# A change to a kernel

A Trainium2 kernel in raw Bass. Each change is traced through the code before it is run; then its result is given, and at the end why.

## The inputs

From the reference program:

~~~python
D_MODEL = 1024
BATCH = 1
SEQ = 256
DEPTH = 1
MEM_LEN = 256
EPS = 1e-6
DA_HEADS = 4
DA_QK_DIM = 64
DA_V_DIM = 2 * DA_QK_DIM
DA_WIDTH = DA_HEADS * DA_V_DIM
QK_WIDTH = DA_HEADS * 2 * DA_QK_DIM
POOL_WINDOWS = (2, 4, 8, 16)
POOL_GROUPS = len(POOL_WINDOWS)
POOL_WIDTH = D_MODEL - DA_WIDTH
POOL_GROUP_DIM = POOL_WIDTH // POOL_GROUPS
MIX_WIDTH = DA_WIDTH + POOL_WIDTH
IN_WIDTH = 2 * QK_WIDTH + DA_WIDTH + POOL_WIDTH
ROPE_THETA = 500000.0
ROPE_DIM = DA_QK_DIM // 4
BLOCK_Q = 128
X_HEADS = 4
X_HEAD_DIM = D_MODEL // X_HEADS
D_FF = -(-(8 * D_MODEL) // (3 * 256)) * 256
DEPTH_2 = 2
CHUNK = 64
N_MEM = 256
HEAD_DIM = 64
MIX_WIDTH_2 = (D_MODEL * 3) // 4
N_MIX_HEADS = MIX_WIDTH_2 // HEAD_DIM
MEM_WIDTH = D_MODEL - MIX_WIDTH_2
N_MEM_HEADS = MEM_WIDTH // HEAD_DIM
D_FF_2 = 2816
DECAY_LORA = 64
AAA_LORA = 64
GATE_LORA = 128
Q_BLOCK = 128
N_MIXERS = 2
N_RWKV = (DEPTH_2 + 1) // 2
N_SB = DEPTH_2 // 2
ALPHA = (2 * DEPTH_2) ** 0.25
LN_EPS = 1e-5
def setup_inputs(seed=0):
    out = dict(first_inputs(seed))
    for name, value in second_inputs(seed + 1).items():
        if name != "x":
            out[name + "_2"] = value
    return out
def setup_inputs(seed=0):
    import zlib
    import numpy as np
    out = dict(_drawn_inputs(seed))
    spreads = {}
    factors = {'lambda_k1': 3.031,
     'lambda_q2': 3.196,
     'g_subln': 4.406,
     'g_mix_post': 3.342,
     'g_x_pre': 3.855,
     'g_mem': 2.754,
     'g_x_post': 4.129,
     'g_ffn_pre': 3.661,
     'g_ffn_post': 5.366,
     'rwkv_w_up_2': 8.0,
     'rwkv_k_k_2': 2.899,
     'rwkv_lnx_g_2': 8.0,
     'rwkv_lnx_b_2': 8.0}
    for name, (base, spread) in spreads.items():
        noise = np.random.default_rng([zlib.crc32(name.encode()), seed]).standard_normal(out[name].shape)
        drawn = base * np.exp(spread * noise) if base else spread * noise
        out[name] = __import__('jax').numpy.asarray(drawn.astype(out[name].dtype))
    for name, factor in factors.items():
        out[name] = (out[name] * factor).astype(out[name].dtype)
    return out
~~~

## The kernel

This version passes the check below. Parts that the changes do not touch are left out, as marked.

~~~python
import math
from contextlib import ExitStack
import numpy as np
import concourse.bass as bass
from concourse import mybir
F32 = mybir.dt.float32
F32R = mybir.dt.float32r
I32 = mybir.dt.int32
ALU = mybir.AluOpType
ACT = mybir.ActivationFunctionType
AX = mybir.AxisListType
P = 128
T = 256
D = 1024
FF = 2816
NF = FF // P
LAM0 = 0.8 - 0.6 * math.exp(0.0)
EPS = 1e-6
LN_EPS = 1e-5
LNX_EPS = 64e-5
ALPHA = 4.0 ** 0.25
C7 = 768
NEG = -3.0e38
DEC = -math.exp(-0.5)
NR, NH = 4, 6
TAIL = 3
UW = 1024
K_ID, K_AM, K_SU, K_IU, K_M1, K_SL, K_LV = 0, 128, 512, 640, 768, 896, 1024
K_ONE, K_SEL2, K_FREQ, K_BO, K_SELH = 1408, 1536, 1538, 1546, 1674
NCST = K_SELH + C7
RW = [(2304, 256), (768, 512), (1280, 256), (0, 512), (512, 256), (1536, 512), (2048, 256), (2560, 256)]
LATE = [6, 7, 0, 1, 2, 3, 4, 5]
# ... lines 33 to 45 stand in the diff
    def new(self, *names):
        self.n += 1
        for name in names:
            assert self.value.setdefault(name, self.n) == self.n, name
        return self.sem
    def by(self, *name):
        return (self.sem, self.value[name]) if self.written else (self.sem, 1)
class Dry:
    def then_inc(self, sem, n):
        return self
    def __getattr__(self, name):
        return lambda *a, **k: self
def cols(w, k0, nk, n0, n):
    return w[k0 * P:(k0 + nk) * P, n0:n0 + n].rearrange("(k p) n -> p k n", p=P)
def chunk(name, w, n0, n, nk=8):
    per = UW // n
    return [((name, n0), cols(w, k, per, n0, n), per, n) for k in range(0, nk, per)]
def ffn_units(nm, g, u, d):
    up = [chunk(nm + "g", g, n, min(512, FF - n)) + chunk(nm + "u", u, n, min(512, FF - n)) for n in range(0, FF, 512)]
    return sum(up, []) + chunk(nm + "d", d, 0, D, NF)
def weight_units(I):
    plan = []
    for n in range(4):
        plan += chunk("w_in", I["w_in"], 512 * n, 512)
    for n in range(3):
# ... lines 71 to 91 left out
def build_program(nc, I, cst_in, band_in, out):
    es = ExitStack()
    with es:
        sem = lambda n: es.enter_context(nc.semaphore(n))
        sb = lambda n, s, d=F32: es.enter_context(nc.sbuf_tensor(n, s, d))
        pe_done, act_done, dve_done, pool_done = (Steps(sem(n)) for n in ("pe_done", "act_done", "dve_done", "pool_done"))
# ... lines 98 to 114 left out
        xf = nc.alloc_sbuf_tensor_at("xf", [P, 2, 2048], F32, offset=at)
# ... lines 116 to 118 left out
        junk = sb("junk", [P, D])
# ... lines 120 to 125 left out
        def lay(offset, *specs):
            made = []
            for name, shape, *dtype in specs:
                made.append(nc.alloc_sbuf_tensor_at(name, shape, dtype[0] if dtype else F32, offset=offset))
                offset += -(-4 * math.prod(shape[1:]) // 64) * 64
            return (*made, offset)
# ... lines 132 to 134 left out
        xn, v_sb, u_sb, band, wpool, lam_in, rope, pT, _ = lay(
            inner, ("xn", [P, 2, D]), ("v_sb", [P, 2, 512]), ("u_sb", [P, 2, 512]), ("band", [P, 8 * T]),
            ("wpool", [P, 4, P]), ("lam_in", [P, 4, 64]), ("rope", [P, 16 * 16]), ("aT", [P, 4, 3, P]))
        xn2, pbx, pTx, m2, _ = lay(inner, ("xn2", [P, 2, D]), ("pbx", [P, 4, 2, T]), ("pTx", [P, 2, 2, T]),
                                   ("m2", [P, 2, D]))
        qk, xqT = tmp, qkT
        ffn_tiles = []
        for f in range(5):
            hb, hh, hl, _ = lay(above if f < 2 else base, (f"fhb{f}", [P, 2, 2, 512]), (f"fhh{f}", [P, NF, T], F32R),
                                (f"fhl{f}", [P, NF, T], F32R))
            ffn_tiles.append((hb, hh, hl))
        (Rr, Kk, Vv, KK, AA, BV, Vtm, mqT, mo, DD, gup, zsc, i24, iT, at1) = lay(
            base, *((f"r{n}", [P, 6, T]) for n in ("R", "K", "V", "KK", "AA", "BV")), ("rVtm", [P, 2, C7]),
            ("rmq", [P, 2, T]), ("rmo", [P, 2, T]), ("rDD", [P, 2, T]), ("rgup", [P, C7]), ("rzsc", [P, 6]),
            ("ri24", [P, 24]), ("riT", [12, T]))
        ga, at2 = lay(at1, ("rga", [P, 3080]))
        gb2, at3 = lay(at2, ("rgb2", [P, 3072]))
        gc, _ = lay(at3, ("rgc", [P, 3840]))
        six = lambda a: a.rearrange("p (c t) -> p c t", t=T)
        LD, w1, w2 = six(ga[:, 0:1536]), six(gb2[:, 0:1536]), six(gb2[:, 1536:3072])
        zs = ga[:, 1536:1536 + 6 * (T + 1)].rearrange("p (s k t) -> p s k t", s=3, k=2)
        wab = gc[:, 0:C7]
        rpb = gc[:, 768:2816].rearrange("p (h b t) -> p h b t", h=4, b=2)
        rpT = gc[:, 2816:3840].rearrange("p (h b t) -> p h b t", h=2, b=2)
        XI = ga[:, 0:3072].rearrange("p (m t) -> p m t", t=P)
        XIg = lambda g: XI[:, 4 * g:4 * g + 4, :]
        AP = xf[:, :, :].rearrange("p a n -> p (a n)")[:, 0:3072].rearrange("p (m t) -> p m t", t=P)
# ... lines 162 to 169 stand in the diff
        MR = [a.rearrange("p (m t) -> p m t", t=P) for a in
              (gc[:, 0:1536], gb[:, :, :].rearrange("p a n -> p (a n)")[:, 0:1536])]
        BM = [a.rearrange("p (m t) -> p m t", t=2 * P) for a in
              (gb2[:, :], xf[:, :, :].rearrange("p a n -> p (a n)")[:, 0:3072])]
        khT, nbT, Xs = gc[:, 1536:2304], gc[:, 2304:3072], gc[:, 3072:3840]
        Us = [xf[:, 1, 1024:1024 + C7], ga[:, 0:C7]]
        Z0 = junk[:, 0:C7].rearrange("p (c d) -> p c d", d=P)
        sqs = ga[:, C7:2 * C7]
        oc = Vv[:, :, :].rearrange("p c t -> p (c t)").rearrange("p (b n) -> p b n", b=2)
        ryh = nc.alloc_sbuf_tensor_at("ryh", [P, 6, T], F32R, offset=at1)
        ryl = nc.alloc_sbuf_tensor_at("ryl", [P, 6, T], F32R, offset=at2)
        rym = nc.alloc_sbuf_tensor_at("rym", [P, 4, T], F32R, offset=at3 + 4 * 1536)
        NS, FIRST = 8, 5
        byh, byl, qT, kT, smq, smo, vt, m3, m3n, sa, sw, spb, spT, _ = lay(
            base, ("byh", [P, 8, T], F32R), ("byl", [P, 8, T], F32R), ("bqT", [P, 6, T]), ("bkT", [P, 6, T]),
            ("bmq", [P, 2, T]), ("bmo", [P, 2, T]), ("bvt", [P, 2, C7]), ("bm3", [P, 384]), ("bm3n", [P, 384]),
            ("bsa", [P, NS, 384]), ("bsw", [P, NS, 384]), ("bpbm", [P, 4, 2, T]), ("bpTm", [P, 2, 2, T]))
        ident = cst[:, K_ID:K_ID + P]
        C = lambda k, n, p=P: cst[0:p, k:k + n]
        M_ = lambda k, n=P: C(k, n).bitcast(I32)
        hf = [slice(k * T, k * T + T) for k in range(2)]
        hs = [slice(nh * 512, nh * 512 + 512) for nh in range(2)]
        rows = [slice(rb * P, rb * P + P) for rb in range(2)]
        pair = lambda b: ps[b][:, :].rearrange("p (k t) -> p k t", k=2)
        four = lambda b: ps[b][:, :].rearrange("p (k t) -> p k t", k=4)
# ... lines 195 to 206 left out
        for i, (key, *_) in enumerate(plan):
            UNITS.setdefault(key, []).append(i)
        after = lambda name, n0, j=-1: UNITS[name, n0][j] + NH + 1
# ... lines 210 to 217 left out
        NORMS = {"f1": (7, 0.5, "rw"), "wo0": (9, 1.0, "g2"), "f2": (11, 0.5, "g3"), "f3": (13, 0.5, "sb"),
# ... lines 219 to 228 left out
        half_q = lambda mq: (lambda h, tb: [(mq[64 * (h % 2):64 * (h % 2) + 64, h // 2, rows[tb]],
                                             mk2[64 * (h % 2):64 * (h % 2) + 64, h // 2, :])])
        wide_v = lambda h: [lambda mb, j=j: vx[:, mb, (2 * h + j) * P:(2 * h + j + 1) * P] for j in range(2)]
        half_v = lambda h: [lambda mb: mv2[:, mb, (h // 2) * P:(h // 2) * P + P]]
        MEMS = {"x": (256 ** -0.5, wide_q, wide_v, pbx, pTx, (4, 5), (4, 5), (2, 3)),
                "r": (0.125, half_q(mqT), half_v, rpb, rpT, (6, 7), (6, 4), (7, 5)),
                "s": (0.125, half_q(smq), half_v, spb, spT, (6, 7), (0, 1), (0, 1))}
        mem_st = lambda h, k: st[:, 128 + 8 * h + k:130 + 8 * h + k]
        KEYS = (slice(0, P), slice(P, 3 * P))
        pbuf = qk[:, 0:2, :].rearrange("p b d -> p (b d)")[:, 0:1536].rearrange("p (s m k) -> p s m k", s=2, m=2)
        sc8 = 64 ** -0.5
        da_banks = lambda h: (4, 5) if h % 2 == 0 else (6, 7)
        da_st = lambda h, k, i, m=0, n=2: st[:, 72 + 16 * (h % 2) + 4 * k + 2 * i + m:72 + 16 * (h % 2) + 4 * k + 2 * i + m + n]
        pooled_T = xn[:, :, :].rearrange("p b d -> p (b d)")[:, 0:1024].rearrange("p (g t) -> p g t", g=4)
        bandv = band[:, :].rearrange("p (s g t) -> p s g t", s=2, g=4)
        dan = u_sb
        H = lambda h, ck: (slice(64 * (h % 2), 64 * (h % 2) + 64), h // 2, rows[ck])
        cut_ = lambda a, bl, w: a.rearrange("p (n two b) -> p n two b", two=2, b=bl)[:, :, w, :]
        NB = (4, 2)
        heads = lambda q: range(8 * q, 8 * q + 2 * NB[q])
        hcol = lambda h: slice(64 * (h % 8), 64 * (h % 8) + 64)
        wide = lambda a, q: a[:, 512 * q:512 * q + P * NB[q]]
        hd = lambda a: a.rearrange("p (h d) -> p h d", d=64)
        z_slot = {j: k % 3 for k, j in enumerate((18, 6, 8, 10, 0, 2, 4, 12, 14, 16))}
        z_before = {10: 18, 0: 6, 2: 8, 4: 10, 12: 0, 14: 2, 16: 4}
# ... lines 254 to 260 stand in the diff
                sp.dma_start(raw[:, i % NR, :].rearrange("p (k n) -> p k n", k=nk), src).then_inc(raw_in[i % NR], 16)
            x_rows = I["x"][0].rearrange("(b p) d -> p b d", p=P)
            sp.dma_start(x[:, 0, :], x_rows[:, 0, :]).then_inc(x_in[0], 16)
            sp.dma_start(cst[:, 0:P], cst_in[:, 0:P]).then_inc(id_in, 16)
            load(0)
            sp.dma_start(x[:, 1, :], x_rows[:, 1, :]).then_inc(x_in[1], 16)
            for i in range(1, NR):
                load(i)
            for i in range(NR, NU):
                sp.wait_ge(*dve_done.by("lo", i - NR))
                load(i)
            for rb in range(2):
                sp.wait_ge(*dve_done.by("norm", "f4", rb, 1))
                sp.dma_start(out[0, rows[rb], :], x[:, rb, :]).then_inc(x_out, 16)
            sp.wait_ge(x_out, 32)
        def pool_program(pool):
            def gain(n, *free):
                if free:
                    pool.wait_ge(*free)
                pool.dma_start(gain_at(n), GAINS[n].partition_broadcast(P)).then_inc(gain_in[n % 2], 16)
            def power(key, var, rs):
                pool.wait_ge(*dve_done.by("ms", *key))
                pool.tensor_tensor(rs, var, mhalf[:, 0:var.free_size()], ALU.pow).then_inc(pool_done.new(("rs", *key)), 1)
            def row_power(key, rb):
                power((key, rb), st[:, rb:rb + 1], st[:, 2 + rb:3 + rb])
            def sum_power(key, rb):
# ... lines 287 to 300 left out
            for name, n in VROWS:
# ... lines 302 to 304 left out
                elif len(src.shape) == 2:
                    src = src.rearrange("a d -> (a d)")
                pool.dma_start(vrow[vplace[name]:vplace[name] + n, :], src.rearrange("(r p) -> r p", p=P)).then_inc(vec_in, 16)
            for j, name in enumerate(("lambda_q1", "lambda_q2", "lambda_k1", "lambda_k2")):
# ... lines 309 to 316 left out
                power(("dan", i), st[:, 104 + 4 * i:108 + 4 * i], st[:, 112 + 4 * i:116 + 4 * i])
            gain(2, *dve_done.by("xn", "in", 1))
            gain(3, *dve_done.by("xn", "mem", 1))
            sum_power("mix", 0)
            sum_power("mix", 1)
            row_power("q", 0)
            row_power("q", 1)
            pool.wait_ge(*pe_done.by("dn", "mix", 1))
            pool.dma_start(m2[:, :, :], I["mem_2"][0].rearrange("(b p) d -> p b d", p=P)).then_inc(mem_in, 16)
            gain(4, *dve_done.by("scaled", "mix", 1))
            gain(5, *dve_done.by("xn", "q", 1))
            sum_power("xo", 0)
            row_power("g0", 0)
            sum_power("xo", 1)
            row_power("g0", 1)
            gain(6, *dve_done.by("scaled", "xo", 1))
            sum_power("f0", 0)
            sum_power("f0", 1)
            gain(7, *dve_done.by("xn", "g0", 1))
            gain(8, *dve_done.by("scaled", "f0", 1))
            scale_x("g1")
            var_power("f1", 0)
            var_power("f1", 1)
            pool.wait_ge(*dve_done.by("T", "rw", 1, 1))
            pool.dma_start(wab[0:64, :], I["rwkv_w_up_2"][0]).then_inc(lora_in, 16)
# ... lines 342 to 347 stand in the diff
            scale_x("rw")
            f3 = lambda a: a.rearrange("p c t -> p (c t)").rearrange("p (n t) -> p n t", t=P)
            pool.wait_ge(*dve_done.by("scan", 5))
            pool.tensor_tensor(f3(w2), f3(w1), f3(w1)[:, :, 63:64].to_broadcast([P, 12, P]),
                               ALU.subtract).then_inc(pool_done.new(("lr",)), 1)
            pool.wait_ge(*pool_done.by("lr"))
            pool.tensor_tensor(LD, w2, LD, ALU.subtract).then_inc(pool_done.new(("lp",)), 1)
            pool.wait_ge(*dve_done.by("zt", 10))
            pool.tensor_tensor(KK[:, :, :], Kk[:, :, :], VB("rwkv_k_k_2"), ALU.mult).then_inc(pool_done.new(("kk",)), 1)
            for j in (12, 14, 16):
                s, dst = z_slot[j], z_tile(j)
                mu = V("rwkv_mu_2", j, 2).unsqueeze(2).to_broadcast([P, 2, T])
                pool.wait_ge(*act_done.by("z", j))
                pool.tensor_tensor(dst, zs[:, s, :, 0:T], zs[:, s, :, 1:T + 1], ALU.subtract).then_inc(pool_done.new(("zd", j)), 1)
                pool.wait_ge(*pool_done.by("zd", j))
                pool.tensor_tensor(dst, dst, mu, ALU.mult).then_inc(pool_done.new(("zm", j)), 1)
                pool.wait_ge(*pool_done.by("zm", j))
                pool.tensor_tensor(dst, dst, zs[:, s, :, 1:T + 1], ALU.add).then_inc(pool_done.new(("zt", j)), 1)
            pool.wait_ge(*dve_done.by("kp"))
            pool.wait_ge(*pool_done.by("zt", 16))
            pool.memset(XI, 0.0).then_inc(pool_done.new(("xi0",)), 1)
            pool.wait_ge(*dve_done.by("k1"))
            pool.tensor_tensor(BV[:, :, :], Rr[:, :, :], VB("rwkv_r_k_2"), ALU.mult).then_inc(pool_done.new(("rk",)), 1)
            pool.wait_ge(*pool_done.by("rk"))
            pool.tensor_tensor(BV[:, :, :], BV[:, :, :], Kk[:, :, :], ALU.mult).then_inc(pool_done.new(("bonus",)), 1)
            pool.wait_ge(*dve_done.by("kh"))
# ... lines 374 to 376 left out
            for q in range(3):
                pool.wait_ge(*dve_done.by("bv", q))
# ... lines 379 to 382 left out
            pool.wait_ge(*pe_done.by("inv", NI - 1))
# ... lines 384 to 386 left out
            for ck in range(2):
                for q in range(2):
                    n = 2 * NB[q]
# ... lines 390 to 439 left out
        def act_program(act):
# ... lines 441 to 454 left out
            def turn(name, rb):
                _, hi, _, banks = TURNS[name]
                for g in range(2):
                    act.wait_ge(*pe_done.by("turned", name, rb, g))
# ... lines 459 to 478 left out
            def turned_p(key, h):
                _, _, _, _, pT_, _, banks, _ = MEMS[key]
                act.wait_ge(*pe_done.by("pT", key, h))
                copy(pT_[:, h % 2, :, :], pair(banks[h % len(banks)]), "pT", key, h)
# ... lines 483 to 563 left out
            def turn_a(h):
                act.wait_ge(*pe_done.by("aT", h))
                copy(pT[:, h, :, :], ps[4 + h][:, 0:384].rearrange("p (k t) -> p k t", k=3), "aT", h)
# ... lines 567 to 685 left out
            def f_a(q):
                act.wait_ge(*pe_done.by("fa", q))
                for k in range(2):
                    c = 2 * q + k
                    fn(AA[:, c, :], ps[6 + q % 2][:, hf[k]], ACT.Sigmoid, "a", c, bias=V("rwkv_a0_2", c))
# ... lines 691 to 740 left out
            def turned(name, q, bank, n, dst):
                act.wait_ge(*pe_done.by(name, q))
                copy(dst[:, 512 * q:512 * q + n * P], ps[bank][:, 0:n * P], name, q)
            def x_start(q):
                act.wait_ge(*pe_done.by("x", 0, q))
                copy(wide(Xs, q), ps[6 + q][:, 0:P * NB[q]], "x", 0, q)
            def u_of(ck, q):
                act.wait_ge(*pe_done.by("u", ck, q))
                copy(wide(Us[ck], q), ps[(2 if ck else 6) + q][:, 0:P * NB[q]], "u", ck, q)
            act.wait_ge(*dve_done.by("gram", 2, 1))
            for i in range(4):
                copy(by_row[strip[i], 0:C7].rearrange("p (m t) -> p m t", t=32), AP[strip[i], :, strip[i]], "by_row", i)
            one("r", 0)
            one("r", 1)
            for q in range(2):
                turned("v_t0", q, 2 + q, NB[q], Vtm[:, 0, :])
            one("r", 2)
            one("r", 3)
            for q in range(2):
                turned("v_t1", q, 2 + q, NB[q], Vtm[:, 1, :])
            for h in (0, 2):
                turned_p("r", h)
                turned_p("r", h + 1)
                two("r", h)
                two("r", h + 1)
            act.wait_ge(*pool_done.by("xi0"))
# ... lines 767 to 782 stand in the diff
            act.wait_ge(*pe_done.by("zst", 1))
            copy(rym[:, 0:2, :], mo[:, :, :], "rym")
            hi_to(after("wo0", 0, 0))
            for q in range(2):
                act.wait_ge(*pe_done.by("x", 1, q))
                copy(wide(Xs, q), ps[2 + q][:, 0:P * NB[q]], "x", 1, q)
            u_of(1, 0)
            u_of(1, 1)
            for ck in range(2):
                for q in range(2):
                    act.wait_ge(*dve_done.by("yc", ck, q))
                    fn(hd(wide(sqs, q)), hd(wide(oc[:, ck, :], q)), ACT.Square, "y2", ck, q)
            hi_to(after("wo0", 0, 1))
            for q in range(3):
                act.wait_ge(*dve_done.by("gated", q))
                copy(ryh[:, 2 * q:2 * q + 2, :], Kk[:, 2 * q:2 * q + 2, :], "ryh", q)
            hi_to(after("wo0", 0, 4))
            turn("g2", 0)
            more()
            turn("g2", 1)
            ffn(2, -4)
            turn("g3", 0)
            more()
            turn("g3", 1)
            ffn(3, -4)
# ... lines 808 to 908 left out
        def dve_program(dve):
# ... lines 910 to 918 left out
            def tt(o, a, b, op, *label):
                dve.tensor_tensor(o, a, b, op).then_inc(dve_done.new(label), 1)
# ... lines 921 to 926 left out
            def lower(lo, src, hi, *label):
                tt(lo, src, hi.bitcast(F32), ALU.subtract, *label)
# ... lines 929 to 942 left out
            def sum_mean(name, rb):
                a, m = 8 + 2 * rb, st[:, 12 + rb:13 + rb]
                dve.wait_ge(*act_done.by("sq", name, rb, 1))
                tt(m, st[:, a:a + 1], st[:, a + 1:a + 2], ALU.add, "sum", name, rb)
# ... lines 947 to 954 left out
            def add(name, rb, src):
                for nh in range(2):
                    dve.wait_ge(*dve_done.by("scaled" if nh else "scaling", name, rb))
                    tt(x[:, rb, hs[nh]], x[:, rb, hs[nh]], src[:, rb, hs[nh]], ALU.add, "added", name, rb, nh)
            def ln_add(name, alpha):
                n, scale_, to = NORMS[name]
                def sum_in(rb, nh):
                    stt(x[:, rb, hs[nh]], ps[DN[rb][nh]][:, :], scale_, x[:, rb, hs[nh]], ALU.mult, ALU.add, "sum", name, rb, nh)
                def norm(rb):
# ... lines 964 to 977 left out
                    for nh, s in enumerate(hs):
# ... lines 979 to 988 left out
                if to:
                    turn_half(to, 0, 0)
                sum_in(1, 1)
                if to:
                    turn_half(to, 0, 1)
                norm(1)
                more()
                if to:
                    turn(to, 1)
            def ffn(f, last):
                hb, hh, hl = ffn_tiles[f]
                lo_to(after(f"f{f}u", 0))
                for rb in range(2):
# ... lines 1002 to 1004 left out
                    tt(h, h, ps[6 + rb][:, :], ALU.mult, "mul", f, 0, rb)
                for c in range(1, 6):
# ... lines 1007 to 1012 left out
                    for q in range(wide_of(c)):
# ... lines 1014 to 1016 left out
                        tt(h, h, ps[2 + q][:, :], ALU.mult, "mul", f, c, q)
# ... lines 1018 to 1052 left out
            tt(lam_in[:, 0:2, :], lam_in[:, 0:2, :], lam_in[:, 2:4, :], ALU.mult, "lam_mul")
# ... lines 1054 to 1059 left out
            tt(R3(0), st[:, 68:70].unsqueeze(2).to_broadcast([P, 2, 8]), C(K_FREQ, 8).unsqueeze(1).to_broadcast([P, 2, 8]),
# ... lines 1061 to 1067 left out
            for k, c in enumerate((c1, c2, 2 * math.pi - c1 - c2)):
# ... lines 1069 to 1079 left out
            tt(nlam, st[:, 65:66], st[:, 64:65], ALU.subtract, "lam_diff")
# ... lines 1081 to 1083 left out
            for rb in range(2):
# ... lines 1085 to 1088 left out
                tt(w4[0], t1, cs, ALU.mult, "rope0", rb)
                tt(w4[1], t2, sn, ALU.mult, "rope1", rb)
                tt(w4[2], t2, cs, ALU.mult, "rope2", rb)
                tt(w4[3], t1, sn, ALU.mult, "rope3", rb)
                dve.wait_ge(*dve_done.by("rope3", rb))
                tt(t1, w4[0], w4[1], ALU.subtract, "rope4", rb)
                tt(t2, w4[2], w4[3], ALU.add, "rope", rb)
# ... lines 1096 to 1099 left out
            def scores(h):
                s = h % 2
                for m in range(2):
                    dve.wait_ge(*pe_done.by("sc", h, m))
                    tt(pbuf[:, s, m, :], ps[da_banks(h)[m]][:, 0:384], C(K_AM, 384), ALU.add, "masked", h, m)
# ... lines 1105 to 1113 left out
                tt(o2, o2, nlam.to_broadcast([P, 2]), ALU.mult, "sc_lam", h)
# ... lines 1115 to 1136 left out
            for i in range(2):
# ... lines 1138 to 1143 left out
                tt(dan[:, i, :].rearrange("p (h d) -> p h d", h=4), ps[4 + i][:, :].rearrange("p (h d) -> p h d", h=4),
# ... lines 1145 to 1208 left out
            def z_in(j):
                cur, dst = zs[:, z_slot[j], :, 1:T + 1], z_tile(j)
                dve.wait_ge(*act_done.by("z", j))
                tt(dst, zs[:, z_slot[j], :, 0:T], cur, ALU.subtract, "zd", j)
# ... lines 1213 to 1223 left out
            def unit_k(q):
                two_, b = slice(2 * q, 2 * q + 2), (4, 6, 7)[q]
                dve.wait_ge(*pe_done.by("unit", q))
                tt(KK[:, two_, :], KK[:, two_, :], pair(b), ALU.mult, "uk", q)
                tt(AA[:, two_, :], AA[:, two_, :], pair(b), ALU.mult, "u", q)
# ... lines 1229 to 1241 left out
            tt(zsc[:, :], L4[:, :, 0, P - 1], L4[:, :, 0, 63], ALU.subtract, "zsc0")
            dve.wait_ge(*dve_done.by("zsc0"))
            tt(zsc[:, :], zsc[:, :], L4[:, :, 1, 63], ALU.add, "zsc")
# ... lines 1245 to 1252 left out
            dve.reciprocal(i24[:, :], i24[:, :]).then_inc(dve_done.new(("n2",)), 1)
            z_in(4)
            lo_to(after("rw", 1536, 0))
            dve.wait_ge(*act_done.by("a", 5))
            stt(BV[:, :, :], AA[:, :, :], -1.0, VB("rwkv_k_a_2"), ALU.add, ALU.mult, "ka")
            lo_to(after("rw", 1536, 1))
            dve.wait_ge(*dve_done.by("ka"))
            dve.wait_ge(*pool_done.by("kk"))
            stt(AA[:, :, :], KK[:, :, :], -1.0, AA[:, :, :], ALU.mult, ALU.mult, "nb")
            lo_to(after("rw", 1536, 2))
            dve.wait_ge(*dve_done.by("nb"))
            dve.wait_ge(*act_done.by("kk2"))
            tt(KK[:, :, :], KK[:, :, :], LD, ALU.mult, "kp")
            lo_to(after("rw", 1536, 3))
            tt(AA[:, :, :], AA[:, :, :], w1, ALU.mult, "b")
            lo_to(after("rw", 2048, 0))
            dve.wait_ge(*dve_done.by("b"))
            unit_k(0)
            lo_to(after("rw", 2048, 1))
            unit_k(1)
            unit_k(2)
            lo_to(after("rw", 2560))
            def gram_a(g):
                for par in range(2):
                    dve.wait_ge(*pe_done.by("gram", g, par))
# ... lines 1278 to 1289 stand in the diff
            def one_x(h):
                _, _, _, _, _, banks, *_ = MEMS["r"]
                dve.wait_ge(*pe_done.by("one", "r", h))
                reduce(mem_st(h, 0), pair(banks[h % 2]), ALU.max, "mx", "r", h)
                dve.wait_ge(*dve_done.by("mx", "r", h))
                ts(mem_st(h, 2), mem_st(h, 0), -0.125, None, ALU.mult, ALU.bypass, "nm", "r", h)
            def one_p(h):
                dve.wait_ge(*act_done.by("e", "r", h, 1))
                dve.reciprocal(mem_st(h, 6), mem_st(h, 4)).then_inc(dve_done.new(("rc", "r", h)), 1)
                dve.wait_ge(*dve_done.by("rc", "r", h))
                for tb in range(2):
                    ts(rpb[:, h, tb, :], rpb[:, h, tb, :], mem_st(h, 6)[:, tb:tb + 1], None, ALU.mult, ALU.bypass,
                       "p", "r", h, tb)
            def inv_a(i):
                lv, g = level(i)
                dve.wait_ge(*pe_done.by("q", i))
                tt(Qm[i % 3], ps[2 + i % 2][:, 0:256].rearrange("p (k t) -> p k t", k=4),
                   C(K_LV + 64 * lv, 64).unsqueeze(1).to_broadcast([P, 4, 64]), ALU.mult, "qm", i)
            def inv_b(i):
                lv, g = level(i)
                bl = 2 << lv
                xo = cut_(XIg(g).rearrange("p m t -> p (m t)"), bl, 1)
                dve.wait_ge(*pe_done.by("inv", i))
                tt(xo, xo, ps[4 + i % 2][:, 0:256].rearrange("p (n b) -> p n b", b=bl), ALU.add, "xi", i)
            def gram_b(ck, g, par, b0):
                of = lambda a, p: a[:, 4 * g + p:4 * g + p + 3:2, :]
                dve.wait_ge(*pe_done.by("ga", ck, g, par))
                dve.wait_ge(*(pool_done.by("bm1", g) if ck else pool_done.by("mr0")))
                dve.copy_predicated(of(BM[ck], par), M_(K_SU, 2 * P).unsqueeze(1).to_broadcast([P, 2, 2 * P]),
                                    pair(b0)).then_inc(dve_done.new(("bm", ck, g, par)), 1)
                dve.wait_ge(*pe_done.by("gb", ck, g, par))
                dve.copy_predicated(of(MR[ck], 1 - par), M_(K_IU).unsqueeze(1).to_broadcast([P, 2, P]),
                                    ps[b0 + 1][:, 0:T].rearrange("p (k t) -> p k t", k=2)).then_inc(dve_done.new(("mr", ck, g, par)), 1)
            def z_of(q):
                dve.wait_ge(*pe_done.by("zst", q))
                for k in range(NB[q]):
                    c = 4 * q + k
                    stt(Z0[:, c, :], ps[4 + q][:, k * P:k * P + P], zsc[:, c:c + 1], C(K_BO, P), ALU.mult, ALU.mult, "z0s", c)
            for g in range(3):
                gram_a(g)
            one_x(0)
            one_x(1)
# ... lines 1332 to 1337 stand in the diff
            one_x(2)
# ... lines 1339 to 1351 stand in the diff
            tt(Rr[:, :, :], Rr[:, :, :], w2, ALU.mult, "r")
            tt(Kk[:, :, :], Kk[:, :, :], w1, ALU.mult, "kh")
            for i in range(NI + 2):
                if i < NI:
                    inv_a(i)
                if i >= 2:
                    inv_b(i - 2)
                name, *to = FILL.get(i, ("",))
                if name == "bv":
                    q, = to
                    two_ = slice(2 * q, 2 * q + 2)
                    dve.wait_ge(*pe_done.by("bo", q))
                    tt(BV[:, two_, :], Vv[:, two_, :], pair(6 + q % 2), ALU.mult, "bv", q)
                elif name == "gram_b":
                    gram_b(0, *to, 6)
            dve.wait_ge(*act_done.by("ze"))
            gram_b(1, 0, 0, 0)
            gram_b(1, 0, 1, 2)
            z_of(0)
            gram_b(1, 1, 0, 0)
            z_of(1)
            gram_b(1, 1, 1, 2)
            gram_b(1, 2, 0, 6)
            gram_b(1, 2, 1, 2)
            dve.wait_ge(*act_done.by("rym"))
            lower(rym[:, 2:4, :], mo[:, :, :], rym[:, 0:2, :], "rym")
            lo_to(after("wo0", 0, 0))
            for ck in range(2):
                S = lambda k, q: st[:, 144 + 12 * k + 8 * q:144 + 12 * k + 8 * q + 2 * NB[q]]
                each = lambda a, q: a.unsqueeze(2).to_broadcast([P, 2 * NB[q], 64])
                for q in range(2):
                    o3, o = hd(ps[4 + q][:, 0:P * NB[q]]), hd(wide(oc[:, ck, :], q))
# ... lines 1384 to 1388 left out
                    tt(o, o3, each(S(0, q), q), ALU.subtract, "yc", ck, q)
# ... lines 1390 to 1394 left out
                for q in range(2):
                    o = hd(wide(oc[:, ck, :], q))
                    dve.wait_ge(*pool_done.by("rs", "y", ck, q))
                    tt(o, o, each(S(2, q), q), ALU.mult, "y", ck, q)
            lo_to(after("wo0", 0, 1))
            dve.wait_ge(*pool_done.by("bvb", 5))
            for q in range(3):
                two_ = slice(2 * q, 2 * q + 2)
                dve.wait_ge(*pe_done.by("yT", q))
                for k in range(2):
                    c = 2 * q + k
                    stt(Kk[:, c, :], ps[(4, 5, 4)[q]][:, hf[k]], V("rwkv_lnx_g_2", c), BV[:, c, :], ALU.mult, ALU.add, "yk", c)
                dve.wait_ge(*dve_done.by("yk", 2 * q + 1))
                dve.wait_ge(*pe_done.by("gate", q))
                tt(Kk[:, two_, :], Kk[:, two_, :], pair((2, 3, 2)[q]), ALU.mult, "gated", q)
                dve.wait_ge(*act_done.by("ryh", q))
                lower(ryl[:, two_, :], Kk[:, two_, :], ryh[:, two_, :], "ryl", q)
# ... lines 1412 to 1417 left out
            def S(h):
# ... lines 1419 to 1422 left out
                tt(sw[:, h % NS, :], z, a, ALU.subtract, "w", h)
            def L(h):
                s = sw[:, h % NS, :]
                dve.wait_ge(*pe_done.by("L", h))
                tt(s, s, ps[6 + h % 2 if h < FIRST else 2][:, 0:384], ALU.add, "later", h)
# ... lines 1428 to 1485 left out
        def pe_program(pe):
# ... lines 1487 to 1492 left out
            def x_half(name, n0, j, rb, hi, lo, banks, turned=None):
# ... lines 1494 to 1497 left out
                for k in range(nk):
                    kt = j * nk + k
                    if turned and kt % 4 == 0:
                        pe.wait_ge(*dve_done.by("T", turned, rb, kt // 4))
# ... lines 1502 to 1508 left out
            def x_lead(name, n0, banks, turned):
                for j in range(3):
                    x_half(name, n0, j, 0, xh, xl, banks, turned)
            def x_rest(name, n0, banks, turned):
                x_half(name, n0, 3, 0, xh, xl, banks, turned)
                for j in range(4):
                    x_half(name, n0, j, 1, xh, xl, banks, turned)
# ... lines 1516 to 1520 left out
            def w_chunk(name, n0, hi, lo, banks):
                kt = 0
                for j, i in enumerate(UNITS[name, n0]):
# ... lines 1524 to 1538 left out
            def down(name, layer, hi, lo, order):
# ... lines 1540 to 1547 left out
                for n, i in enumerate(units):
# ... lines 1549 to 1560 left out
            def turn_half(name, rb, g):
# ... lines 1562 to 1565 left out
                last.then_inc(pe_done.new(("turned", name, rb, g)), 1)
# ... lines 1567 to 1583 left out
            def one(key, h):
                _, pairs, _, _, _, banks, *_ = MEMS[key]
                for tb in range(2):
                    ab = pairs(h, tb)
                    for j, (l, r) in enumerate(ab):
# ... lines 1589 to 1598 left out
            def turned_p(key, h):
# ... lines 1600 to 1605 left out
                last.then_inc(pe_done.new(("pT", key, h)), 1)
            def two(key, h):
                _, _, tiles, _, pT_, _, _, banks = MEMS[key]
                pe.wait_ge(*act_done.by("pT", key, h))
                for j, tile in enumerate(tiles(h)):
# ... lines 1611 to 1613 left out
            def ffn(f, turned, rest, layer):
                hb, hh, hl = ffn_tiles[f]
                x_lead(f"f{f}g", 0, (2, 3), turned)
                rest(turned, layer, 1)
                x_rest(f"f{f}g", 0, (2, 3), turned)
# ... lines 1619 to 1648 left out
            for j in x_chunk("w_in", 1024, xh, xl, (0, 1)):
# ... lines 1650 to 1653 left out
                elif j == 2:
# ... lines 1655 to 1685 left out
            for j in w_chunk("w_xkv", 0, mh, ml, (0, 1)):
# ... lines 1687 to 1689 left out
                elif j == 1:
# ... lines 1691 to 1693 left out
                elif j == 2:
# ... lines 1695 to 1700 left out
            for j in w_chunk("w_xkv", 512, mh, ml, (2, 3)):
# ... lines 1702 to 1704 left out
                elif j == 1:
                    pe.wait_ge(*dve_done.by("a", 0, 1))
                    turn_a(0)
                elif j == 2:
# ... lines 1709 to 1714 left out
            for j in x_chunk("w_xkv", 1024, mh, ml, (0, 1)):
                if j == 0:
                    scores(3)
                elif j == 1:
                    pe.wait_ge(*dve_done.by("masked", 3, 0))
                    turn_a(2)
                elif j == 3:
# ... lines 1722 to 1724 left out
            for i in range(2):
                for h in range(4):
                    for k in range(i + 1):
                        last = mm(ps[4 + i][:, h * P:h * P + P], pT[:, h, i + k, :], v_sb[:, k, h * P:h * P + P], k == 0, k == i)
                last.then_inc(pe_done.new(("av", i)), 1)
            pe.wait_ge(*act_done.by("vx", 0, 1))
            for n in down("w_out", "mix", *of_x, POOLED):
# ... lines 1732 to 1737 left out
                elif n == 6:
# ... lines 1739 to 1751 left out
            for j in w_chunk("w_xq", 512, xh, xl, (2, 3)):
# ... lines 1753 to 1755 left out
                elif j == 2:
# ... lines 1757 to 1771 left out
            for n in down("w_xo", "xo", *of_x, range(8)):
                if n == 1:
                    turned_p("x", 3)
                elif n == 2:
                    pe.wait_ge(*dve_done.by("two", "x", 0))
                    two("x", 2)
                elif n == 4:
# ... lines 1779 to 1813 left out
            for j in w_chunk("rw", 768, xh, xl, (2, 3)):
# ... lines 1815 to 1818 left out
                elif j == 3:
# ... lines 1820 to 1851 left out
            def gram_a(g):
                for n in range(4):
                    for par in range(2):
                        ck, h = divmod(8 * g + 2 * n + par, 12)
                        last = mm(four((4, 6, 0)[g] + par)[:, n, :], KK[H(h, ck)], AA[H(h, ck)], True, True)
                        if n == 3:
                            last.then_inc(pe_done.new(("gram", g, par)), 1)
            def inv_a(i):
                lv, g = level(i)
# ... lines 1861 to 1867 left out
                for k in range(4):
                    last = mm(bQ[:, 64 * k:64 * k + 64], AP[:, 4 * g + k, :], cut_(XI[:, 4 * g + k, :], 2 << lv, 1), True, True)
                last.then_inc(pe_done.new(("q", i)), 1)
            def inv_b(i):
                b = ps[4 + i % 2]
                pe.wait_ge(*(dve_done.by("xi", i - 2) if i >= 2 else act_done.by(("pT", "two")[i], "r", 3)))
# ... lines 1874 to 1878 left out
            def tiles_turned(name, src, tb, q, bank):
                for k in range(NB[q]):
                    last = pe.transpose(ps[bank][:, k * P:k * P + P], src[:, 4 * q + k, rows[tb]], ident)
                last.then_inc(pe_done.new((name, q)), 1)
            def gram_b(ck, g, par, b0):
                for k in range(2):
                    a, b = H(4 * g + 2 * k + par, ck), H(4 * g + 2 * k + 1 - par, ck)
                    mm(ps[b0][:, 2 * k * P:2 * k * P + P], Kk[a], KK[a], True, True)
                    other = mm(ps[b0 + 1][:, k * P:k * P + P], AA[b], Rr[b], True, True)
                    last = mm(ps[b0][:, 2 * k * P + P:2 * k * P + 2 * P], Kk[a], Rr[a], True, True)
# ... lines 1889 to 1897 left out
            def z_of(q):
                for k in range(NB[q]):
                    s_ = slice((4 * q + k) * P, (4 * q + k + 1) * P)
                    mm(ps[4 + q][:, k * P:k * P + P], khT[:, s_], Vtm[:, 0, s_], True, False)
                    last = mm(ps[4 + q][:, k * P:k * P + P], nbT[:, s_], Us[0][:, s_], False, True)
# ... lines 1903 to 1915 left out
            pe.wait_ge(*act_done.by("mqT"))
            pe.wait_ge(*dve_done.by("u", 2))
            for g in range(3):
                gram_a(g)
            pe.wait_ge(*dve_done.by("gram", 1, 1))
            ones("r", 0)
            pe.wait_ge(*pool_done.by("zt", 16))
            for q in range(2):
                tiles_turned("v_t0", Vv, 0, q, 2 + q)
            pe.wait_ge(*act_done.by("e", "r", 1, 1))
            ones("r", 2)
            for q in range(2):
                pe.wait_ge(*act_done.by("v_t0", q))
                tiles_turned("v_t1", Vv, 1, q, 2 + q)
            pe.wait_ge(*act_done.by("e", "r", 3, 1))
            for h in (0, 2):
                if h:
                    pe.wait_ge(*act_done.by("pT", "r", 0))
                turned_p("r", h)
                if h:
                    pe.wait_ge(*act_done.by("pT", "r", 1))
                turned_p("r", h + 1)
                if h:
                    pe.wait_ge(*act_done.by("two", "r", 0))
                two("r", h)
# ... lines 1941 to 1962 stand in the diff
                    else:
                        pe.wait_ge(*dve_done.by("bv", 0))
                    pe.wait_ge(*pool_done.by("bonus"))
                    mm(ps[6 + q % 2][:, :], C(K_BO, P), BV[:, 2 * q:2 * q + 2, :], True, True).then_inc(pe_done.new(("bo", q)), 1)
                elif name == "gram_b":
                    g, par = to
                    if g or par:
                        pe.wait_ge(*(dve_done.by("mr", 0, g, 0) if par else dve_done.by("mr", 0, g - 1, 1)))
                    else:
                        pe.wait_ge(*dve_done.by("bv", 2))
                    gram_b(0, g, par, 6)
                elif name == "x_start":
                    q, = to
                    pe.wait_ge(*dve_done.by("mr", 0, 2, 1))
                    for h in heads(q):
                        last = mm(ps[6 + q][:, hcol(h)], BM[0][:, h, 0:P], Vtm[:, 0, 64 * h:64 * h + 64], True, True)
                    last.then_inc(pe_done.new(("x", 0, q)), 1)
                if i >= NI:
                    pe.wait_ge(*act_done.by("x", 0, 1))
                    pe.wait_ge(*dve_done.by("xi", NI - 4))
                    u_of(0, i - NI)
            pe.wait_ge(*act_done.by("ti", NI - 1))
            gram_b(1, 0, 0, 0)
            pe.wait_ge(*dve_done.by("qm", NI - 1))
            gram_b(1, 0, 1, 2)
            pe.wait_ge(*dve_done.by("xi", NI - 2))
# ... lines 1989 to 1992 left out
            pe.wait_ge(*dve_done.by("xi", NI - 1))
# ... lines 1994 to 2003 left out
            for n in down("wo0", "wo0", y_hi, y_lo, LATE):
                if n == 0:
                    pe.wait_ge(*dve_done.by("rym"))
                elif n == 1:
# ... lines 2008 to 2010 left out
                    for q in range(2):
                        for k in range(NB[q]):
# ... lines 2013 to 2028 left out
                elif n == 2:
# ... lines 2030 to 2126 left out
            for n in down("wo1", "wo1", lambda kt: byh[:, kt, :], lambda kt: byl[:, kt, :], LATE):
# ... lines 2128 to 2131 left out
                elif n == 1:
# ... lines 2133 to 2135 left out
                elif n == 2:
# ... lines 2137 to 2139 left out
                elif n == 3:
# ... lines 2141 to 2145 left out
                elif n == 4:
# ... lines 2147 to 2151 left out
                elif n == 6:
# ... lines 2153 to 2168 left out
def constants():
# ... lines 2170 to 2186 left out
    f = np.arange(C7)[None, :]
    c[0:12, K_SELH:K_SELH + C7] = np.arange(12)[:, None] == f // 64
# ... lines 2189 to 2220 left out
~~~

## The check

Each version is built for the chip and then run in the instruction-level simulator with its race detector on. The run must end, and the outputs must be finite and agree with the reference within bounds. A version can fail by a data race, a semaphore race, a deadlock, NaN or inf, wrong values, a read of memory that it has not written, or a refusal by the build. The simulator fills memory that was never written with NaN and refuses most reads of bytes that still belong to an earlier tile. The race detector takes semaphore waits and drains, with what follows from them, as order. Queue order serves between TensorE's matmuls and transposes, except in the row-tile case below; on another engine it does not order a compute instruction's write after an earlier compute instruction's read, whatever the distance. It also counts as data races, when nothing orders them, two engines on one PSUM bank and 32-partition quadrant, reads included; two matmuls from different row tiles of one tiling mode into one bank and quadrant; and two Pool instructions in which different Q7 cores both read or both write the same 16 partitions, the cores being counted from each operand's start partition. A wait on an engine's compute instruction covers its earlier compute instructions. Most reads of SBUF or PSUM bytes last written under another tensor's name are refused, padding included.

## Change 1, to the kernel above

~~~diff
--- before.py
+++ after.py
@@ -33,13 +33,13 @@
 SB = [(1536, 512)] + [(n, 256) for n in (0, 768, 2304, 256, 1024, 512, 1280, 2048)]
 POOLED = [4, 5, 6, 7, 0, 1, 2, 3]
 DN = [[6, 7], [0, 1]]
-NI = 18
+NI = 12
 VROWS = [("pool_scale", 4), ("g_subln", 1), ("rwkv_mu_2", 20), ("rwkv_w0_2", 6), ("rwkv_a0_2", 6),
          ("rwkv_k_k_2", 6), ("rwkv_k_a_2", 6), ("rwkv_r_k_2", 6), ("rwkv_lnx_g_2", 6), ("rwkv_lnx_b_2", 6)]
 NV = sum(n for _, n in VROWS)
-FILL = [("nb_t", 0), ("nb_t", 1), ("kh_t", 0), ("kh_t", 1)] + [("bv", q) for q in range(3)]
+FILL = [("bv", q) for q in range(3)]
 FILL += [("gram_b", g, par) for g in range(3) for par in range(2)] + [("x_start", 0), ("x_start", 1)]
-FILL = {i + 2: f for i, f in enumerate(FILL)}
+FILL = {i: f for i, f in enumerate(FILL)}
 class Steps:
     def __init__(self, sem):
         self.sem, self.n, self.value, self.written = sem, 0, {}, False
@@ -162,8 +162,8 @@
         strip = [slice(32 * i, 32 * i + 32) for i in range(4)]
         by_row, by_tile, inverse = junk[:, :], gb[:, 0, :], gb[:, 1, :]
         inverse_by_row, product = by_tile, junk
-        def in_halves(a, at_, rows_, cols_):
-            return bass.AP(a.tensor, a.offset + at_, [list(a.ap[0]), [16 * 32 + 16, 2], list(rows_), list(cols_)])
+        def in_tile(a, at_, rows_, cols_):
+            return bass.AP(a.tensor, a.offset + at_, [list(a.ap[0]), list(rows_), list(cols_)])
         places = (gb[:, 0, :], gb[:, 1, :], junk)
         TI = [a[:, 0:512].rearrange("p (m t) -> p m t", t=P) for a in places]
         Qm = [a[:, 512:768].rearrange("p (m t) -> p m t", t=64) for a in places]
@@ -254,7 +254,7 @@
         z_tile = lambda j: {0: Rr, 1: Kk, 2: Vv, 3: DD}[j // 6][:, j % 6:j % 6 + 2, :]
         z_by = lambda j: (pool_done if 12 <= j < 18 else dve_done).by("zt", j)
         RW_OF = {n0 // P + 2 * q: n0 for n0, n in RW for q in range(n // T)}
-        level = lambda i: (3 + i // 6, i % 6)
+        level = lambda i: (4 + i // 6, i % 6)
         def sync_program(sp):
             def load(i):
                 _, src, nk, _ = plan[i]
@@ -342,6 +342,7 @@
             pool.dma_start(wab[64:128, :], I["rwkv_a_up_2"][0]).then_inc(lora_in, 16)
             pool.dma_start(gup[:, :], I["rwkv_g_up_2"][0]).then_inc(lora_in, 16)
             pool.memset(zs[:, :, :, 0:1], 0.0).then_inc(pool_done.new(("z0",)), 1)
+            pool.memset(by_row[:, C7:1024], 0.0).then_inc(pool_done.new(("by_row0",)), 1)
             pool.memset(inverse, 0.0).then_inc(pool_done.new(("unit0",)), 1)
             pool.wait_ge(*pool_done.by("unit0"))
             pool.memset(inverse[:, 0:1024:33], 1.0).then_inc(pool_done.new(("unit",)), 1)
@@ -767,16 +768,16 @@
             act.wait_ge(*dve_done.by("inverse_by_row"))
             for i in range(4):
                 copy(XI[strip[i], :, strip[i]], inverse_by_row[strip[i], :].rearrange("p (i m) -> p m i", m=32)[:, 0:24, :], "xi", i)
+            for q in range(2):
+                turned("nb_t", q, 6 + q, NB[q], nbT)
+            for q in range(2):
+                turned("kh_t", q, 6 + q, NB[q], khT)
             for i in range(NI + 2):
                 if i < NI:
                     act.wait_ge(*pe_done.by("xt", i))
                     copy(TI[i % 3], four(i % 2), "ti", i)
                 name, *to = FILL.get(i, ("",))
-                if name == "nb_t":
-                    turned("nb_t", *to, 6 + to[0], NB[to[0]], nbT)
-                elif name == "kh_t":
-                    turned("kh_t", *to, 6 + to[0], NB[to[0]], khT)
-                elif name == "x_start":
+                if name == "x_start":
                     x_start(*to)
                 if i >= NI:
                     u_of(0, i - NI)
@@ -1278,12 +1279,12 @@
                     tt(AP[:, 8 * g + par:8 * g + 8:2, :], four((4, 6, 0)[g] + par),
                        C(K_SL, P).unsqueeze(1).to_broadcast([P, 4, P]), ALU.mult, "gram", g, par)
             def substitute(j):
-                n, m = 15 - j, j + 1
-                of = product[:, 0:2 * n * m].rearrange("p (s i c) -> p s i c", s=2, c=m)
-                below = in_halves(inverse, 32 * m, [32, n], [1, m])
+                n, m = 31 - j, j + 1
+                of = product[:, 0:n * m].rearrange("p (i c) -> p i c", c=m)
+                below = in_tile(inverse, 32 * m, [32, n], [1, m])
                 if j:
                     dve.wait_ge(*dve_done.by("inverse", j - 1))
-                tt(of, in_halves(by_tile, 33 * j + 1, [1, n], [0, m]), in_halves(inverse, 32 * j, [0, n], [1, m]),
+                tt(of, in_tile(by_tile, 33 * j + 1, [1, n], [0, m]), in_tile(inverse, 32 * j, [0, n], [1, m]),
                    ALU.mult, "product", j)
                 dve.wait_ge(*dve_done.by("product", j))
                 tt(below, below, of, ALU.add, "inverse", j)
@@ -1332,6 +1333,7 @@
             stt(Kk[:, :, :], BV[:, :, :], 1.0, Kk[:, :, :], ALU.add, ALU.mult, "k1")
             for i in range(4):
                 dve.wait_ge(*act_done.by("by_row", i))
+            dve.wait_ge(*pool_done.by("by_row0"))
             dve.transpose(by_tile, by_row.rearrange("p (m j) -> p j m", j=32)).then_inc(dve_done.new(("by_tile",)), 1)
             one_p(0)
             one_p(1)
@@ -1339,13 +1341,13 @@
             one_x(3)
             dve.wait_ge(*dve_done.by("by_tile"))
             dve.wait_ge(*pool_done.by("unit"))
-            for j in range(7):
+            for j in range(12):
                 substitute(j)
             one_p(2)
             one_p(3)
-            for j in range(7, 15):
+            for j in range(12, 31):
                 substitute(j)
-            dve.wait_ge(*dve_done.by("inverse", 14))
+            dve.wait_ge(*dve_done.by("inverse", 30))
             dve.transpose(inverse_by_row, inverse).then_inc(dve_done.new(("inverse_by_row",)), 1)
             dve.wait_ge(*pool_done.by("bonus"))
             dve.wait_ge(*act_done.by("e1"))
@@ -1941,22 +1943,21 @@
                 if h:
                     pe.wait_ge(*act_done.by("two", "r", 1))
                 two("r", h + 1)
+            pe.wait_ge(*act_done.by("pT", "r", 2))
+            tiles_turned("nb_t", AA, 0, 0, 6)
+            pe.wait_ge(*act_done.by("two", "r", 2))
+            tiles_turned("nb_t", AA, 0, 1, 7)
+            pe.wait_ge(*dve_done.by("kh"))
+            for q in range(2):
+                pe.wait_ge(*act_done.by("nb_t", q))
+                tiles_turned("kh_t", Kk, 0, q, 6 + q)
             for i in range(NI + 2):
                 if i < NI:
                     inv_a(i)
                 if i >= 2:
                     inv_b(i - 2)
                 name, *to = FILL.get(i, ("",))
-                if name == "nb_t":
-                    q, = to
-                    pe.wait_ge(*(act_done.by("two", "r", 2) if q else act_done.by("pT", "r", 2)))
-                    tiles_turned("nb_t", AA, 0, q, 6 + q)
-                elif name == "kh_t":
-                    q, = to
-                    pe.wait_ge(*act_done.by("nb_t", q))
-                    pe.wait_ge(*dve_done.by("kh"))
-                    tiles_turned("kh_t", Kk, 0, q, 6 + q)
-                elif name == "bv":
+                if name == "bv":
                     q, = to
                     if q < 2:
                         pe.wait_ge(*act_done.by("kh_t", q))
~~~

### Trace

1. Hunks in order.
- NI goes from 18 to 12. FILL loses nb_t/kh_t and is keyed from 0: bv at 0..2, gram_b at 3..8, x_start at 9 and 10.
- in_halves (4-D) becomes in_tile (3-D) over gb[:,0], gb[:,1].
- level becomes (4 + i//6, i%6).
- Pool adds a memset of by_row[:, 768:1024] (junk), label by_row0.
- ACT issues the nb_t and kh_t copies before its loop (banks 6, 7, gc 1536:3072).
- substitute uses n = 31-j, m = j+1, with product in junk.
- DVE waits by_row0 before the first transpose.
- Steps 0..11 and 12..30 of substitute replace 0..6 and 7..14. The final wait is inverse 30.
- PE issues the nb_t/kh_t transposes before its loop, with their waits.

2. Layout of the substitution. by_row holds 24 matrices of 32 columns. `by_row.rearrange("p (m j) -> p j m", j=32)` followed by the 32×32 block transpose gives by_tile[m, 32j+i] = A_m[i,j]. The offset `33 * j + 1` is A[j+1, j], and step 1 walks i. The in_tile offset 32j of inverse is row j, columns 0..j. below starts at row j+1, row step 32.
- j=0: n=31, m=1, X[i,0] += A[i,0]·X[0,0].
- j=15: n=16, m=16, product 256 floats, the maximum.
- j=30: n=1, m=31, by_tile index 991, inverse 992..1022.
All stay inside 1024, and all three shapes are [P,n,m]. Row j is complete when step j reads it, since steps 0..j-1 have added to it. This is the full 32-block inverse.

3. Do the remaining levels match? cut_ with bl = 2<<lv gives 32 at lv 4 and 64 at lv 5, merging 32 to 64 and 64 to 128. The former lv 3 merged 16 to 32, which step 2 now covers. The masks at K_LV + 64·lv for lv 4 and 5 end at 1408 = K_ONE. The ACT copy into XI already takes whole 32×32 strips, and the rest of XI is zeroed by xi0. The algebra holds.

4. DVE hazards inside substitute. The Trainium skill (Vector engine page) says the DRAIN does not make a same-engine read-after-write safe, so each pair needs a wait. Step j waits inverse j-1 before reading inverse and before overwriting product, and waits product j before the add. For j=0 by_tile and unit are waited. product overlays by_row, whose read by the transpose is covered by the by_tile wait. The final transpose overwrites by_tile after inverse 30, which covers all its readers. Closed.

5. The padding matrices m = 24..31 read by_row[:, 768:1024]. Could old contents grow through 31 steps? Pool writes zeros under the name junk, and DVE waits by_row0. The ACT copies touch only 0:768, so they do not overlap. Is the memset ordered after the earlier junk users? It follows `T rw 1 1`, which DVE issues after the f1 norm, itself behind the ffn norm whose ACT squares are waited through `sq`. Lines are left out between that point and the gram; no printed line other than the memset uses junk there. Both memsets start at partition 0, so each Q7 core keeps its own partitions. unit0 and unit are later Pool increments with their own labels. No fault is shown.

6. PE block ahead of the loop. nb_t 0 goes to bank 6 after ACT `pT r 2` (h=2 uses bank 6). nb_t 1 goes to bank 7 after ACT `two r 2` (bank 7). kh_t q waits act nb_t q, so the bank has been read, and `kh` covers Kk. All four original waits remain, kh now once for both.

7. Is there a cycle? PE waits dve kh and act nb_t. ACT reaches nb_t after inverse_by_row. DVE reaches inverse_by_row and then kh needing by_row copies, e for r 0..3, bonus and e1, none of them behind the hoisted PE block. bonus needs only k1, before the substitution. The e1 line is left out, but DVE needed it before any inv_a in the passing order too, and the printed ACT stretch from by_row to the loop lacks it, so it lies earlier. PE inv_a(0) comes after kh_t 1, which ACT can serve. No cycle.

8. Does the earlier ACT copy overwrite live data? nbT q=0 is gc 2304:2816, rpb h=3, read by the PE transpose for r 3 before nb_t in queue order. nbT q=1 is 2816:3072, rpT slot 0, read by two r 2, also earlier on PE. khT 1536:2304 covers parts of rpb h=1 and h=2, likewise consumed. The ACT wait on the transpose's increment covers these reads. Closed.

9. Fill steps.
- i=0: bo 0 waits act kh_t 0 and bonus, bank 6.
- i=1: bank 7 after kh_t 1.
- i=2: bank 6 after bv 0.
- i=3: gram_b waits bv 2, covering both banks, and later ones chain on mr. DVE waits mr0, which Pool issues after kh and before its bv waits.
- i=9, 10: x_start after mr 0 2 1, due on DVE at i=8.
- i=12, 13: u_of waits xi 8. Level 5 runs i=6..11, so 6, 7, 8 are groups 0..2, the twelve heads of ck 0. ACT and DVE consume the same indices.

10. Rotating buffers. 12 is divisible by 2 and 3, as 18 is, so the last uses keep banks 1, 3, 5. The waits on ti 11, qm 11, xi 10 and xi 11 guard gram_b(1) and what follows. TI[0] over inverse_by_row: ti 0 waits pe xt 0, whose matmul takes XI. Its wait on the ACT xi copies lies in inv_a's left-out lines, which the diff does not alter. bank 4 at i=0 and bank 5 at i=1 still have their pT/two r 3 waits.

11. Weighing. The arithmetic is complete, every moved copy keeps its waits, and no cycle shows. The riskiest new access is the early Pool memset of junk 768:1024. `dve.wait_ge(*pool_done.by("by_row0"))` closes its read side, and the `T rw 1 1` wait closes the earlier writers, with unseen users between as the residual risk. The forecast is a pass.

Verdict before the run: it passes the check (chance of passing: 83 in 100).

### Result

The version passed the check. It also gave the right result on a Trainium2 chip.

## Why change 1 passed

A near version produced NaN or inf:

~~~text
NonfiniteError: junk has 2 nonfinite elements, 0.006764069264069264%
~~~

From that version to this one:

~~~diff
--- before.py
+++ after.py
@@ -343,4 +343,5 @@
             pool.dma_start(gup[:, :], I["rwkv_g_up_2"][0]).then_inc(lora_in, 16)
             pool.memset(zs[:, :, :, 0:1], 0.0).then_inc(pool_done.new(("z0",)), 1)
+            pool.memset(by_row[:, C7:1024], 0.0).then_inc(pool_done.new(("by_row0",)), 1)
             pool.memset(inverse, 0.0).then_inc(pool_done.new(("unit0",)), 1)
             pool.wait_ge(*pool_done.by("unit0"))
@@ -1333,4 +1334,5 @@
             for i in range(4):
                 dve.wait_ge(*act_done.by("by_row", i))
+            dve.wait_ge(*pool_done.by("by_row0"))
             dve.transpose(by_tile, by_row.rearrange("p (m j) -> p j m", j=32)).then_inc(dve_done.new(("by_tile",)), 1)
             one_p(0)
~~~

The new solve makes 31 steps over 32-row blocks. Its DVE operations cover all 128 partitions, including padding matrices 24 to 31 of each group of 32. Those come from `by_row[:, 768:1024]`, which the ACT copies never write.

`pool.memset(by_row[:, C7:1024], 0.0)` and the DVE wait on `by_row0` make them zero, so the padding blocks stay identity.

The near version lacks both lines. Two elements at 0.006764069264069264% mean 29568 elements, or 128 × 231. The product size is (31-j)(j+1), and 231 fits j = 10 or j = 20 only. The message therefore fits a `product` write in junk part way through the solve. Likely finite leftovers were taken as coefficients and grew until they overflowed; the leftover values are not printed.

ACT copies back only `[:, 0:24, :]`, so the padding never reaches XI, but the check also refuses inf or NaN on the way. This rule comes from the check and the message.

The kernel before the change read the same padding without zeroing it. It solved only 16-row blocks in 15 steps, and its pass shows that the values stayed finite there.

The other risk, the shortened schedule, is held by `act_done.by("nb_t", q)`, `dve_done.by("kh")` and `level` at 4 + i // 6.

The trace in hindsight. The forecast was right. Step 5 decided it: it asked whether old padding contents could grow through 31 steps and closed that with the memset and the `by_row0` wait. Step 2 supplied the block size and the product shapes. Steps 5, 7, 9 and 10 rested partly on left-out lines: junk's earlier users, the `e1` increment, the place of `mr0`, and the wait in `inv_a` on the XI copies. The simulator pass settles those doubts for the check.

To carry over. When a padded block solve is lengthened, check who writes the padding lanes that every step also computes. Leftovers that stayed finite over 15 steps can overflow over 31, even if the results are discarded.
